# A change to a kernel

A Trainium2 kernel in Tile for eight cores. Each change is traced through the code before it is run; then its result is given, and at the end why.

## The inputs

From the reference program:

~~~python
D_MODEL = 1024
BATCH = 1
SEQ = 2048
DEPTH = 1
HEAD_DIM = 64
N_Q_HEADS = 16
N_KV_HEADS = 4
GROUP = N_Q_HEADS // N_KV_HEADS
ATTN_WIDTH = N_Q_HEADS * HEAD_DIM
KV_WIDTH = N_KV_HEADS * HEAD_DIM
WINDOW = 128
BLOCK = 128
ROT_DIM = HEAD_DIM // 4
ROPE_THETA = 500000.0
NEG_INF = -1e30
LRU_WIDTH = 1024
LRU_BLOCKS = 16
LRU_BLOCK_W = LRU_WIDTH // LRU_BLOCKS
CONV_W = 4
LRU_C = 8.0
MIX_WIDTH = ATTN_WIDTH + LRU_WIDTH
IN_DIM = ATTN_WIDTH + 2 * KV_WIDTH + ATTN_WIDTH + 2 * LRU_WIDTH
SPLITS = tuple(np.cumsum([ATTN_WIDTH, KV_WIDTH, KV_WIDTH, ATTN_WIDTH, LRU_WIDTH]).tolist())
EPS = 1e-6
kernel_name = "hymba_swa_sink_rglru_hybrid"
_drawn_inputs = setup_float32
def setup_float32(seed: int = 0) -> dict:
    key = jax.random.key(0)
    ks = jax.random.split(key, 16)
    f32 = jnp.float32
    x = jax.random.normal(ks[0], (BATCH, SEQ, D_MODEL), f32)
    ln_gain = 1.0 + 0.02 * jax.random.normal(ks[1], (DEPTH, D_MODEL), f32)
    w_in = jax.random.normal(ks[2], (DEPTH, D_MODEL, IN_DIM), f32) * D_MODEL ** -0.5
    sinks = 0.5 * jax.random.normal(ks[3], (DEPTH, N_Q_HEADS), f32)
    conv_w = jax.random.normal(ks[4], (DEPTH, CONV_W, LRU_WIDTH), f32) * CONV_W ** -0.5
    conv_b = 0.02 * jax.random.normal(ks[5], (DEPTH, LRU_WIDTH), f32)
    w_rgate = jax.random.normal(ks[6], (DEPTH, LRU_BLOCKS, LRU_BLOCK_W, LRU_BLOCK_W), f32) * LRU_BLOCK_W ** -0.5
    b_rgate = 0.02 * jax.random.normal(ks[7], (DEPTH, LRU_WIDTH), f32)
    w_igate = jax.random.normal(ks[8], (DEPTH, LRU_BLOCKS, LRU_BLOCK_W, LRU_BLOCK_W), f32) * LRU_BLOCK_W ** -0.5
    b_igate = 0.02 * jax.random.normal(ks[9], (DEPTH, LRU_WIDTH), f32)
    a0 = jax.random.uniform(ks[10], (DEPTH, LRU_WIDTH), f32, 0.9, 0.999)
    sig = a0 ** (1.0 / LRU_C)
    lru_lambda = jnp.log(sig) - jnp.log1p(-sig)
    attn_out_gain = 1.0 + 0.02 * jax.random.normal(ks[11], (DEPTH, ATTN_WIDTH), f32)
    lru_out_gain = 1.0 + 0.02 * jax.random.normal(ks[12], (DEPTH, LRU_WIDTH), f32)
    w_out = jax.random.normal(ks[13], (DEPTH, MIX_WIDTH, D_MODEL), f32) * MIX_WIDTH ** -0.5
    final_gain = 1.0 + 0.02 * jax.random.normal(ks[14], (D_MODEL,), f32)
    return {"x": x, "ln_gain": ln_gain, "w_in": w_in, "sinks": sinks,
            "conv_w": conv_w, "conv_b": conv_b, "w_rgate": w_rgate, "b_rgate": b_rgate,
            "w_igate": w_igate, "b_igate": b_igate, "lru_lambda": lru_lambda,
            "attn_out_gain": attn_out_gain, "lru_out_gain": lru_out_gain,
            "w_out": w_out, "final_gain": final_gain}
def setup_float32(seed=0):
    import zlib
    import numpy as np
    out = dict(_drawn_inputs(seed))
    spreads = {}
    factors = {'sinks': 8.0,
     'b_rgate': 8.0,
     'b_igate': 8.0,
     'attn_out_gain': 5.649,
     'lru_out_gain': 5.897,
     'final_gain': 2.871}
    for name, (base, spread) in spreads.items():
        noise = np.random.default_rng([zlib.crc32(name.encode()), seed]).standard_normal(out[name].shape)
        drawn = base * np.exp(spread * noise) if base else spread * noise
        out[name] = __import__('jax').numpy.asarray(drawn.astype(out[name].dtype))
    for name, factor in factors.items():
        out[name] = (out[name] * factor).astype(out[name].dtype)
    return out
def setup_inputs():
    return {k: jnp.asarray(v).astype(jnp.bfloat16) for k, v in setup_float32(0).items()}
~~~

## The kernel

This version passes the check below. Lines that stand in the diff are not repeated here, as marked.

~~~python
import numpy as np
# ... lines 2 to 7 stand in the diff
F32 = mybir.dt.float32
U16 = mybir.dt.uint16
U32 = mybir.dt.uint32
ACT = mybir.ActivationFunctionType
ALU = mybir.AluOpType
AX = mybir.AxisListType
PSUM = bass.MemoryType.PSUM
NC8 = 8
D = 1024
S = 2048
T = S // NC8
HALO = 128
W = T + HALO
KC = D // 128
QO, KO, VO, GO, XO, LO = 0, 1024, 1280, 1536, 2560, 3584
EPS = 1e-6
NEG = -1e30
BF_NP = ml_dtypes.bfloat16
def input_shard_spec():
    return {}
def _tables():
    pos = np.arange(S, dtype=np.float64)
    inv = 500000.0 ** (-np.arange(0, 16, 2, dtype=np.float64) / 16)
    ang = pos[None, :] * inv[:, None]
    c, s = np.cos(ang), np.sin(ang)
    C = np.ones((64, HALO + S))
    Sn = np.zeros((64, HALO + S))
    C[0:8, HALO:] = c
    C[8:16, HALO:] = c
    Sn[0:8, HALO:] = -s
    Sn[8:16, HALO:] = s
    C = np.concatenate([C, C], 0)
    Sn = np.concatenate([Sn, Sn], 0)
    P = np.zeros((128, 128))
    for b in (0, 64):
        for d in range(8):
            P[b + 8 + d, b + d] = 1.0
            P[b + d, b + 8 + d] = 1.0
    F = np.zeros((NC8, 128, 18), np.float32)
    for p in range(NC8):
        for r in range(NC8):
            F[p, :, r] = 1.0 if r < p else 0.0
            F[p, :, 8 + r] = 0.0 if (r < p) else 1.0
        F[p, :, 8] = 0.0
        F[p, :, 16] = 0.0 if p == 0 else 1.0
        F[p, :, 17] = NEG if p == 0 else 0.0
    return C.astype(BF_NP), Sn.astype(BF_NP), P.astype(BF_NP), F
def kernel(tc, ins, outs):
    nc = tc.nc
    out = outs[0]
    Cn, Sn, Pn, Fn = _tables()
    tC = nc.inline_tensor(Cn, name="tab_cos")
    tS = nc.inline_tensor(Sn, name="tab_sin")
    tP = nc.inline_tensor(Pn, name="tab_perm")
    tF = nc.inline_tensor(Fn, name="tab_flags")
    pid = nc.sync.partition_id()
    V, A, G, PE = nc.vector, nc.scalar, nc.gpsimd, nc.tensor
    win = ins["w_in"][0].rearrange("(k p) n -> p k n", p=128)
    wout = ins["w_out"][0].rearrange("(k p) n -> p k n", p=128)
    x = ins["x"][0]
    groups = [list(range(NC8))]
    with (
        tc.tile_pool(name="const", bufs=1) as cp,
        tc.tile_pool(name="work", bufs=1) as wp,
        tc.tile_pool(name="rot", bufs=2) as rp,
        tc.tile_pool(name="pmm", bufs=3, space=PSUM) as pmm,
        tc.tile_pool(name="pss", bufs=2, space=PSUM) as pss,
        tc.tile_pool(name="ptp", bufs=1, space=PSUM) as ptp,
    ):
        xs = [cp.tile([128, D], BF, name=f"xs{t}") for t in range(3)]
# ... lines 78 to 118 stand in the diff
        nc.sync.dma_start(out=sinT[:], in_=tS[:, bass.ds(pid * T, W)])
# ... lines 120 to 205 stand in the diff
            tr = rp.tile([128, T], F32, name="tr")
# ... lines 207 to 245 stand in the diff
        m2 = flags[:, 8:16].unsqueeze(1).to_broadcast([128, KC, NC8])
        V.tensor_tensor(ca[:], allc[:, :, 0, :].rearrange("p r c -> p c r"), m1, ALU.mult)
        V.tensor_tensor(ca[:], ca[:], m2, ALU.add)
        V.memset(ca[:, :, 0:1], 0.0)
        V.tensor_tensor(ch[:], allc[:, :, 1, :].rearrange("p r c -> p c r"), m1, ALU.mult)
        hs = wp.tile([128, KC, NC8], F32, name="hs")
# ... lines 252 to 264 stand in the diff
            pm = pmm.tile([128, 512], F32, name="mm")
            for k in range(KC):
# ... lines 267 to 273 stand in the diff
            t2 = rp.tile([128, 512], BF, name="qt2")[:, 0:W]
            V.tensor_tensor(t2, pp[:, 0:W], sinT[:], ALU.mult)
            for e in range(2):
                r = slice(e * 64, e * 64 + 64)
                V.tensor_tensor(kT[r, g2 * 2 + e, :], t1[r, :], t2[r, :], ALU.add)
                nc.sync.dma_start(out=kT[64 - e * 64:128 - e * 64, g2 * 2 + e, :], in_=kT[r, g2 * 2 + e, :])
        vv = wp.tile([128, 3, 4, 65], BF, name="vv")
        G.memset(vv[:, :, :, 64:65], 1.0)
        for t in range(3):
            pm = pmm.tile([128, 4, 64], F32, name="mm")
            for k in range(KC):
# ... lines 285 to 292 stand in the diff
                for k in range(KC):
                    PE.matmul(pm[:, j, :], wl[f"q{c // 4}"][:, k, (c % 4) * 128:(c % 4) * 128 + 128], hT[:, k, HALO:W],
# ... lines 295 to 300 stand in the diff
            sb = sinT[:, HALO:W].unsqueeze(1).to_broadcast([128, 2, T])
            t1 = rp.tile([128, 2, T], BF, name="qt1")
            V.tensor_tensor(t1[:], qr[:], cb, ALU.mult)
# ... lines 304 to 398 stand in the diff
~~~

## The check

Each version is built for the chip and then run in the instruction-level simulator with its race detector on. The run must end, and the outputs must be finite and agree with the reference within bounds. A version can fail by a data race, a semaphore race, a deadlock, NaN or inf, wrong values, a read of memory that it has not written, or a refusal by the build. The simulator fills memory that was never written with NaN and refuses most reads of bytes that still belong to an earlier tile. Tile gives a tile its slot at its first write; tiles of one tag take their slots in the order in which the code first writes them, while other ready work may be reordered; a deadlock over slots is found when the kernel is built.

## Change 1, to the kernel above

~~~diff
--- before.py
+++ after.py
@@ -2,6 +2,7 @@
 import ml_dtypes
 import concourse.bass as bass
 import concourse.tile as tile
+from concourse.libnrt import PhysicalAddress, get_dma_mask_from_physical, logical_to_physical_core_id
 from concourse import mybir
 from concourse.masks import make_identity
 BF = mybir.dt.bfloat16
@@ -78,41 +79,34 @@
         nc.sync.dma_start(out=xs[1][:], in_=x[bass.ds(pid * T, 128), :])
         nc.sync.dma_start(out=xs[2][:], in_=x[bass.ds(pid * T + 128, 128), :])
         nc.sync.dma_start(out=xs[0][:], in_=x[bass.ds((pid * T + (S - HALO)) % S, 128), :])
-        flags = cp.tile([128, 18], F32, name="flags")
-        nc.sync.dma_start(out=flags[:], in_=tF[bass.ds(pid, 1), :, :].rearrange("a p n -> (a p) n"))
-        NV = 88
+        grow = cp.tile([8, 128], BF, name="grow")
+        nc.scalar.dma_start(out=grow[:], in_=ins["ln_gain"][0].rearrange("(c p) -> c p", p=128))
+        NV = 80
         vrow = cp.tile([NV, 128], BF, name="vrow")
-        vecs = [("ln_gain", 8), ("conv_b", 8), ("b_rgate", 8), ("b_igate", 8), ("lru_lambda", 8),
-                ("lru_out_gain", 8), ("attn_out_gain", 8)]
         off = {}
         o = 0
-        for n, c in vecs:
-            nc.scalar.dma_start(out=vrow[o:o + c, :], in_=ins[n][0].rearrange("(c p) -> c p", p=128))
+        for n, c in [("conv_b", 8), ("b_rgate", 8), ("b_igate", 8), ("lru_lambda", 8),
+                     ("lru_out_gain", 8), ("attn_out_gain", 8)]:
+            (nc.scalar if o < 24 else nc.gpsimd).dma_start(out=vrow[o:o + c, :], in_=ins[n][0].rearrange("(c p) -> c p", p=128))
             off[n] = o
             o += c
         nc.scalar.dma_start(out=vrow[o:o + 32, :], in_=ins["conv_w"][0].rearrange("t (c p) -> (t c) p", p=128))
         off["conv_w"] = o
-        wrb = cp.tile([128, KC, 128], BF, name="wrb")
-        wib = cp.tile([128, KC, 128], BF, name="wib")
-        G.memset(wrb[:], 0.0)
-        G.memset(wib[:], 0.0)
-        for t, n in ((wrb, "w_rgate"), (wib, "w_igate")):
-            src = ins[n][0].rearrange("(c two) i d -> two i c d", two=2)
-            nc.scalar.dma_start(out=t[0:64, :, 0:64], in_=src[0])
-            nc.scalar.dma_start(out=t[64:128, :, 64:128], in_=src[1])
+        wx = cp.tile([128, KC, D], BF, name="wx")
+        wlr = cp.tile([128, KC, D], BF, name="wlr")
+        for i in range(4):
+            nc.sync.dma_start(out=wx[:, :, i * 256:(i + 1) * 256], in_=win[:, :, XO + i * 256:XO + (i + 1) * 256])
+        flags = cp.tile([128, 18], F32, name="flags")
+        nc.sync.dma_start(out=flags[:], in_=tF[bass.ds(pid, 1), :, :].rearrange("a p n -> (a p) n"))
+        for i in range(2):
+            nc.sync.dma_start(out=wlr[:, :, i * 512:(i + 1) * 512], in_=win[:, :, LO + i * 512:LO + (i + 1) * 512])
         wl = {}
         def load_w(name, c0, cols):
             t = cp.tile([128, KC, cols], BF, name="w_" + name)
             nc.sync.dma_start(out=t[:], in_=win[:, :, c0:c0 + cols])
             wl[name] = t
-        wx = cp.tile([128, KC, D], BF, name="wx")
-        wlr = cp.tile([128, KC, D], BF, name="wlr")
-        for i in range(4):
-            nc.sync.dma_start(out=wx[:, :, i * 256:(i + 1) * 256], in_=win[:, :, XO + i * 256:XO + (i + 1) * 256])
         for i in range(2):
-            nc.sync.dma_start(out=wlr[:, :, i * 512:(i + 1) * 512], in_=win[:, :, LO + i * 512:LO + (i + 1) * 512])
-        perm = cp.tile([128, 128], BF, name="perm")
-        nc.scalar.dma_start(out=perm[:], in_=tP[:, :])
+            load_w(f"g{i}", GO + i * 512, 512)
         cosT = cp.tile([128, W], BF, name="cosT")
         sinT = cp.tile([128, W], BF, name="sinT")
         nc.sync.dma_start(out=cosT[:], in_=tC[:, bass.ds(pid * T, W)])
@@ -120,86 +114,102 @@
         load_w("kv", KO, 512)
         for i in range(2):
             load_w(f"q{i}", QO + i * 512, 512)
-        for i in range(2):
-            load_w(f"g{i}", GO + i * 512, 512)
-        sinkb = cp.tile([128, 16], BF, name="sinkb")
-        nc.scalar.dma_start(out=sinkb[:], in_=ins["sinks"][0].partition_broadcast(128))
-        fgb = cp.tile([128, D], BF, name="fgb")
-        nc.scalar.dma_start(out=fgb[:], in_=ins["final_gain"][:].partition_broadcast(128))
         wo = cp.tile([128, 16, D], BF, name="wo")
         for i in range(4):
             j = (i + 2) % 4
             nc.sync.dma_start(out=wo[:, 4 * j:4 * j + 4, :], in_=wout[:, 4 * j:4 * j + 4, :])
+        warm = cp.tile([128, 512], BF, name="warm")
+        V.memset(warm[:], 0.0)
+        mtmp = cp.tile([128, 128], F32, name="mtmp")
+        V.memset(mtmp[:], 1.0)
+        mcur = cp.tile([128, 128], BF, name="mcur")
+        V.memset(mcur[:], 1.0)
+        mhalf = cp.tile([128, 4], F32, name="mhalf")
+        V.memset(mhalf[:], -0.5)
+        ones = cp.tile([128, 1], BF, name="ones")
+        V.memset(ones[:], 1.0)
+        wrb = cp.tile([128, KC, 128], BF, name="wrb")
+        wib = cp.tile([128, KC, 128], BF, name="wib")
+        V.memset(wrb[:], 0.0)
+        V.memset(wib[:], 0.0)
         ident = cp.tile([128, 128], BF, name="ident")
         make_identity(nc, ident[:])
-        mhalf = cp.tile([128, 4], F32, name="mhalf")
-        G.memset(mhalf[:], -0.5)
-        ones = cp.tile([128, 1], BF, name="ones")
-        G.memset(ones[:], 1.0)
+        for t, n in ((wrb, "w_rgate"), (wib, "w_igate")):
+            src = ins[n][0].rearrange("(c two) i d -> two i c d", two=2)
+            nc.gpsimd.dma_start(out=t[0:64, :, 0:64], in_=src[0])
+            nc.gpsimd.dma_start(out=t[64:128, :, 64:128], in_=src[1])
+        perm = cp.tile([128, 128], BF, name="perm")
+        nc.gpsimd.dma_start(out=perm[:], in_=tP[:, :])
+        sinkb = cp.tile([128, 16], BF, name="sinkb")
+        nc.gpsimd.dma_start(out=sinkb[:], in_=ins["sinks"][0].partition_broadcast(128))
+        fgb = cp.tile([128, D], BF, name="fgb")
+        nc.gpsimd.dma_start(out=fgb[:], in_=ins["final_gain"][:].partition_broadcast(128))
         selm = cp.tile([128, 128], U32, name="selm")
-        mtmp = cp.tile([128, 128], F32, name="mtmp")
-        V.memset(mtmp[:], 1.0)
         G.affine_select(out=mtmp[:], in_=mtmp[:], compare_op=ALU.is_gt, fill=0.0, base=0,
                         pattern=[[1, 128]], channel_multiplier=-1)
-        V.tensor_copy(selm[:], mtmp[:])
-        mcur = cp.tile([128, 128], BF, name="mcur")
-        mprv = cp.tile([128, 128], BF, name="mprv")
-        V.memset(mcur[:], 1.0)
-        V.memset(mprv[:], 1.0)
         G.affine_select(out=mcur[:], in_=mcur[:], compare_op=ALU.is_ge, fill=0.0, base=0,
                         pattern=[[1, 128]], channel_multiplier=-1)
-        G.affine_select(out=mprv[:], in_=mprv[:], compare_op=ALU.is_gt, fill=0.0, base=0,
-                        pattern=[[-1, 128]], channel_multiplier=1)
-        nsink = cp.tile([128, 16], F32, name="nsink")
-        V.tensor_scalar(nsink[:], sinkb[:], -1.0, None, ALU.mult)
+        pw = pmm.tile([128, 512], F32, name="mm")
+        for i in range(10):
+            PE.matmul(pw[:], warm[:, 0:128], warm[:], start=True, stop=True)
+        def expand(dst, srcvec, n):
+            V.tensor_copy(dst[:], srcvec.unsqueeze(2).to_broadcast([128, 8, n]))
+        pv = ptp.tile([128, 8], BF, name="tp")
+        PE.transpose(pv[:], grow[:], ident[0:8, 0:8])
+        gln = cp.tile([128, KC, 128], BF, name="gln")
+        expand(gln, pv[:], 128)
+        hT = cp.tile([128, KC, W], BF, name="hT")
+        ss = cp.tile([128, 3], F32, name="ss")
+        rr = cp.tile([128, 3], F32, name="rr")
+        for t in (1, 2, 0):
+            junk = rp.tile([128, D], BF, name="junk")
+            if t == 2:
+                V.scalar_tensor_tensor(junk[:], xs[t][:], 1.0, xs[t][:], ALU.mult, ALU.mult, accum_out=ss[:, t:t + 1])
+            else:
+                A.activation(junk[:], xs[t][:], ACT.Square, accum_out=ss[:, t:t + 1])
+            G.tensor_scalar(ss[:, t:t + 1], ss[:, t:t + 1], 1.0 / D, EPS, ALU.mult, ALU.add)
+            G.tensor_tensor(rr[:, t:t + 1], ss[:, t:t + 1], mhalf[:, 0:1], ALU.pow)
+            if t == 0:
+                G.tensor_tensor(rr[:, 0:1], rr[:, 0:1], flags[:, 16:17], ALU.mult)
+            h = rp.tile([128, D], BF, name="h")
+            V.tensor_scalar(h[:], xs[t][:], rr[:, t:t + 1], None, ALU.mult)
+            ph = pmm.tile([128, KC, 128], BF, name="mm")
+            for k in range(KC):
+                PE.transpose(ph[:, k, :], h[:, k * 128:(k + 1) * 128], ident[:])
+            V.tensor_tensor(hT[:, :, t * 128:(t + 1) * 128], ph[:], gln[:], ALU.mult)
         pv = ptp.tile([128, NV], BF, name="tp")
         PE.transpose(pv[:], vrow[:], ident[0:NV, 0:NV])
         vec = cp.tile([128, NV], F32, name="vec")
-        V.tensor_copy(vec[:], pv[:])
-        vecb = cp.tile([128, NV], BF, name="vecb")
-        V.tensor_copy(vecb[:], pv[:])
+        A.copy(vec[:], pv[:])
         def vc(name, i):
             return vec[:, off[name] + i: off[name] + i + 1]
         hbr = cp.tile([128, 16], F32, name="hbr")
         V.tensor_scalar(hbr[:], vec[:, off["b_rgate"]:off["b_rgate"] + 16], 0.5, None, ALU.mult)
         sp = cp.tile([128, 8], F32, name="sp")
-        A.activation(sp[:], vec[:, off["lru_lambda"]:off["lru_lambda"] + 8], ACT.Softplus, scale=-1.0)
+        lamv = vec[:, off["lru_lambda"]:off["lru_lambda"] + 8]
+        A.activation(sp[:], lamv, ACT.Softplus, scale=-1.0)
         chn = cp.tile([128, 8], F32, name="chn")
         V.tensor_scalar(chn[:], sp[:], -4.0, None, ALU.mult)
         chp = cp.tile([128, 8], F32, name="chp")
         V.tensor_scalar(chp[:], sp[:], 4.0, None, ALU.mult)
-        hT = cp.tile([128, KC, W], BF, name="hT")
-        ss = cp.tile([128, 3], F32, name="ss")
-        rr = cp.tile([128, 3], F32, name="rr")
-        for t in (1, 2, 0):
-            junk = wp.tile([128, D], BF, name="junk")
-            A.activation(junk[:], xs[t][:], ACT.Square, accum_out=ss[:, t:t + 1])
-            V.tensor_scalar(ss[:, t:t + 1], ss[:, t:t + 1], 1.0 / D, EPS, ALU.mult, ALU.add)
-            G.tensor_tensor(rr[:, t:t + 1], ss[:, t:t + 1], mhalf[:, 0:1], ALU.pow)
-            if t == 0:
-                V.tensor_tensor(rr[:, 0:1], rr[:, 0:1], flags[:, 16:17], ALU.mult)
-            h = rp.tile([128, D], BF, name="h")
-            V.tensor_scalar(h[:], xs[t][:], rr[:, t:t + 1], None, ALU.mult)
-            ph = pss.tile([128, KC, 128], BF, name="s")
-            for k in range(KC):
-                PE.transpose(ph[:, k, :], h[:, k * 128:(k + 1) * 128], ident[:])
-            V.tensor_tensor(hT[:, :, t * 128:(t + 1) * 128], ph[:],
-                            vecb[:, off["ln_gain"]:off["ln_gain"] + 8].unsqueeze(2).to_broadcast([128, 8, 128]), ALU.mult)
         u = wp.tile([128, KC, T], BF, name="u")
         a = wp.tile([128, KC, T], F32, name="a")
         w2 = wp.tile([128, KC, T], F32, name="w2")
         iu = wp.tile([128, KC, T], BF, name="iu")
         sr = wp.tile([128, KC], F32, name="sr")
-        for c in range(KC):
-            pm = pmm.tile([128, 512], F32, name="mm")
-            for k in range(KC):
-                PE.matmul(pm[:, 0:T + 3], wx[:, k, c * 128:c * 128 + 128], hT[:, k, HALO - 3:W],
-                          start=k == 0, stop=k == KC - 1)
-            t0 = rp.tile([128, T], F32, name="cv")
-            A.activation(t0[:], pm[:, 0:T], ACT.Identity, bias=vc("conv_b", c), scale=vc("conv_w", c))
-            for tap in (1, 2, 3):
-                dst = u[:, c, :] if tap == 3 else t0[:]
-                V.scalar_tensor_tensor(dst, pm[:, tap:tap + T], vc("conv_w", tap * 8 + c), t0[:], ALU.mult, ALU.add)
+        def lru_x(P):
+            pm = pss.tile([128, 2, 512], F32, name="s")
+            for j in range(2):
+                c = 2 * P + j
+                for k in range(KC):
+                    PE.matmul(pm[:, j, 0:T + 3], wx[:, k, c * 128:c * 128 + 128], hT[:, k, HALO - 3:W],
+                              start=k == 0, stop=k == KC - 1)
+                t0 = rp.tile([128, T], F32, name="cv")
+                A.activation(t0[:], pm[:, j, 0:T], ACT.Identity, bias=vc("conv_b", c), scale=vc("conv_w", c))
+                for tap in (1, 2, 3):
+                    dst = u[:, c, :] if tap == 3 else t0[:]
+                    V.scalar_tensor_tensor(dst, pm[:, j, tap:tap + T], vc("conv_w", tap * 8 + c), t0[:], ALU.mult, ALU.add)
+        def lru_g(c):
             pg = pmm.tile([128, 2, T], F32, name="mm")
             PE.matmul(pg[:, 0, :], wrb[:, c, :], u[:, c, :], start=True, stop=True)
             PE.matmul(pg[:, 1, :], wib[:, c, :], u[:, c, :], start=True, stop=True)
@@ -207,39 +217,66 @@
             A.activation(tr[:], pg[:, 0, :], ACT.Tanh, bias=hbr[:, c:c + 1], scale=0.5, accum_out=sr[:, c:c + 1])
             ti = rp.tile([128, T], BF, name="ti")
             A.activation(ti[:], pg[:, 1, :], ACT.Tanh, bias=hbr[:, 8 + c:9 + c], scale=0.5)
-            V.scalar_tensor_tensor(iu[:, c, :], ti[:], 1.0, u[:, c, :], ALU.add, ALU.mult)
+            G.tensor_tensor(iu[:, c, :], ti[:], u[:, c, :], ALU.mult)
+            G.tensor_tensor(iu[:, c, :], iu[:, c, :], u[:, c, :], ALU.add)
             A.activation(a[:, c, :], tr[:], ACT.Exp, bias=chn[:, c:c + 1], scale=chn[:, c:c + 1])
             th = rp.tile([128, T], F32, name="th")
             A.activation(th[:], tr[:], ACT.Tanh, bias=chp[:, c:c + 1], scale=chp[:, c:c + 1])
-            a2 = rp.tile([128, T], BF, name="a2")
+            a2 = rp.tile([128, T], F32, name="a2")
             G.tensor_tensor(a2[:], a[:, c, :], a[:, c, :], ALU.mult)
             V.scalar_tensor_tensor(w2[:, c, :], a2[:], 1.0, th[:], ALU.add, ALU.mult)
+        lru_x(0)
+        for P in range(1, 4):
+            lru_x(P)
+            lru_g(2 * P - 2)
+            lru_g(2 * P - 1)
         sgl = wp.tile([128, KC, T], BF, name="sgl")
-        for c2 in range(4):
-            pm = pmm.tile([128, 2, T], F32, name="mm")
-            for j in range(2):
-                c = c2 * 2 + j
+        pl = []
+        for hf in range(2):
+            pm = pss.tile([128, 4, T], F32, name="s")
+            pl.append(pm)
+            for j in range(4):
+                c = hf * 4 + j
                 for k in range(KC):
                     PE.matmul(pm[:, j, :], wlr[:, k, c * 128:c * 128 + 128], hT[:, k, HALO:W],
                               start=k == 0, stop=k == KC - 1)
-            A.activation(sgl[:, 2 * c2:2 * c2 + 2, :], pm[:], ACT.Silu)
-        uu = wp.tile([128, KC, T], F32, name="w2")
-        sq = wp.tile([128, KC, T], BF, name="sq")
-        A.activation(sq[:], w2[:], ACT.Sqrt, scale=0.25)
-        V.tensor_tensor(uu[:], sq[:], iu[:], ALU.mult)
+            if hf == 0:
+                lru_g(6)
+                lru_g(7)
         carry = wp.tile([128, 2, KC], F32, name="carry")
-        for c in range(KC):
-            hl = rp.tile([128, T], F32, name="cv")
-            V.tensor_tensor_scan(hl[:], a[:, c, :], uu[:, c, :], 0.0, ALU.mult, ALU.add)
-            V.tensor_copy(carry[:, 1, c:c + 1], hl[:, T - 1:T])
         tot = wp.tile([128, KC], F32, name="tot")
         V.scalar_tensor_tensor(tot[:], sr[:], float(T), chn[:], ALU.add, ALU.mult)
         A.activation(carry[:, 0, :], tot[:], ACT.Exp)
+        uu = wp.tile([128, KC, T], F32, name="w2")
+        sq = wp.tile([128, KC, T], BF, name="sq")
+        for hf in range(2):
+            s4 = slice(hf * 4, hf * 4 + 4)
+            A.activation(sq[:, s4], w2[:, s4], ACT.Sqrt, scale=0.25)
+            V.tensor_tensor(uu[:, s4], sq[:, s4], iu[:, s4], ALU.mult)
+            for c in range(hf * 4, hf * 4 + 4):
+                hl = rp.tile([128, T], F32, name="cv")
+                V.tensor_tensor_scan(hl[:], a[:, c, :], uu[:, c, :], 0.0, ALU.mult, ALU.add)
+                G.tensor_copy(carry[:, 1, c:c + 1], hl[:, T - 1:T])
+        for hf in range(2):
+            A.activation(sgl[:, hf * 4:hf * 4 + 4, :], pl[hf][:], ACT.Silu)
         allc = wp.tile([128, NC8, 2, KC], F32, name="allc")
         with tc.collective(replica_groups=groups, shared_outs=[allc[:]], sems=1) as cc:
             inc = cc.remote_dma_broadcast_einops(allc[:], carry[:], remote_sem=cc.sems[0],
                                                  repeat="R p a c -> S p R a c")
             cc.wait_inc(cc.sems[0], inc, acquire=[allc[:]])
+        sga = cp.tile([128, 2, D], BF, name="w_sga")
+        for n in range(2):
+            for b in range(2):
+                pm = pmm.tile([128, 512], F32, name="mm")
+                for k in range(KC):
+                    PE.matmul(pm[:], hT[:, k, HALO + b * 128:HALO + (b + 1) * 128], wl[f"g{n}"][:, k, :],
+                              start=k == 0, stop=k == KC - 1)
+                A.activation(sga[:, b, n * 512:(n + 1) * 512], pm[:], ACT.Silu)
+        nsink = cp.tile([128, 16], F32, name="nsink")
+        V.tensor_scalar(nsink[:], sinkb[:], -1.0, None, ALU.mult)
+        V.tensor_copy(selm[:], mtmp[:])
+        gag = cp.tile([128, KC, 128], BF, name="gln")
+        gll = cp.tile([128, KC, 128], BF, name="gll")
         ca = wp.tile([128, KC, NC8], F32, name="ca")
         ch = wp.tile([128, KC, NC8], F32, name="ch")
         m1 = flags[:, 0:8].unsqueeze(1).to_broadcast([128, KC, NC8])
@@ -252,13 +289,15 @@
         V.tensor_tensor_scan(hs[:].rearrange("p c r -> p (c r)"), ca[:].rearrange("p c r -> p (c r)"),
                              ch[:].rearrange("p c r -> p (c r)"), 0.0, ALU.mult, ALU.add)
         ylg = wp.tile([128, KC, T], BF, name="u")
-        h2 = wp.tile([128, KC, T], BF, name="sq")
+        yl = wp.tile([128, KC, T], BF, name="sq")
+        ysq = wp.tile([128, KC, T], BF, name="iu")
         for c in range(KC):
-            V.tensor_tensor_scan(h2[:, c, :], a[:, c, :], uu[:, c, :], hs[:, c, NC8 - 1:NC8], ALU.mult, ALU.add)
-        yl = h2
-        V.tensor_tensor(h2[:], h2[:], sgl[:], ALU.mult)
-        V.tensor_tensor(ylg[:], yl[:], vecb[:, off["lru_out_gain"]:off["lru_out_gain"] + 8].unsqueeze(2).to_broadcast([128, KC, T]), ALU.mult)
-        ysq = wp.tile([128, KC, T], BF, name="iu")
+            V.tensor_tensor_scan(yl[:, c, :], a[:, c, :], uu[:, c, :], hs[:, c, NC8 - 1:NC8], ALU.mult, ALU.add)
+        expand(gll, vec[:, off["lru_out_gain"]:off["lru_out_gain"] + 8], 128)
+        expand(gag, vec[:, off["attn_out_gain"]:off["attn_out_gain"] + 8], 128)
+        V.tensor_tensor(yl[:], yl[:], sgl[:], ALU.mult)
+        V.tensor_tensor(ylg[:].rearrange("p c (b t) -> p c b t", b=2), yl[:].rearrange("p c (b t) -> p c b t", b=2),
+                        gll[:].unsqueeze(2).to_broadcast([128, KC, 2, 128]), ALU.mult)
         G.tensor_tensor(ysq[:], yl[:], yl[:], ALU.mult)
         kT = wp.tile([128, 4, W], BF, name="kT")
         for g2 in range(2):
@@ -267,7 +306,7 @@
                 PE.matmul(pm[:, 0:W], wl["kv"][:, k, g2 * 128:(g2 + 1) * 128], hT[:, k, :], start=k == 0, stop=k == KC - 1)
             kr = rp.tile([128, 512], BF, name="qr")[:, 0:W]
             A.copy(kr, pm[:, 0:W])
-            pp = pmm.tile([128, 512], F32, name="mm")
+            pp = ptp.tile([128, 512], F32, name="tp")
             PE.matmul(pp[:, 0:W], perm[:], kr, start=True, stop=True)
             t1 = rp.tile([128, 512], BF, name="qt1")[:, 0:W]
             V.tensor_tensor(t1, kr, cosT[:], ALU.mult)
@@ -285,8 +324,11 @@
                 PE.matmul(pm[:].rearrange("p g d -> p (g d)"), hT[:, k, t * 128:(t + 1) * 128], wl["kv"][:, k, 256:512],
                           start=k == 0, stop=k == KC - 1)
             A.copy(vv[:, t, :, 0:64], pm[:])
-        qT = wp.tile([128, 8, T], BF, name="qT")
-        for c2 in range(4):
+        vd = wp.tile([128, 2, 4, 65], BF, name="vd")
+        V.tensor_tensor(vd[:], vv[:, 1:3], vv[:, 0:2], ALU.subtract)
+        qT = cp.tile([128, 8, T], BF, name="w_g0")
+        qs = {}
+        def q_mm(c2):
             pm = pmm.tile([128, 2, T], F32, name="mm")
             for j in range(2):
                 c = c2 * 2 + j
@@ -295,6 +337,9 @@
                               start=k == 0, stop=k == KC - 1)
             qr = rp.tile([128, 2, T], BF, name="qr")
             A.copy(qr[:], pm[:])
+            qs[c2] = qr
+        def q_rope(c2):
+            qr = qs[c2]
             pp = pmm.tile([128, 2, T], F32, name="mm")
             PE.matmul(pp[:].rearrange("p j t -> p (j t)"), perm[:], qr[:].rearrange("p j t -> p (j t)"), start=True, stop=True)
             cb = cosT[:, HALO:W].unsqueeze(1).to_broadcast([128, 2, T])
@@ -304,95 +349,163 @@
             t2 = rp.tile([128, 2, T], BF, name="qt2")
             V.tensor_tensor(t2[:], pp[:], sb, ALU.mult)
             V.tensor_tensor(qT[:, c2 * 2: c2 * 2 + 2, :], t1[:], t2[:], ALU.add)
-        sga = cp.tile([128, 2, D], BF, name="w_kv")
-        for n in range(2):
-            for b in range(2):
-                pm = pmm.tile([128, 512], F32, name="mm")
-                for k in range(KC):
-                    PE.matmul(pm[:], hT[:, k, HALO + b * 128:HALO + (b + 1) * 128], wl[f"g{n}"][:, k, :],
-                              start=k == 0, stop=k == KC - 1)
-                A.activation(sga[:, b, n * 512:(n + 1) * 512], pm[:], ACT.Silu)
         selb = selm[:].unsqueeze(1).to_broadcast([128, 4, 128])
         mcb = mcur[:].unsqueeze(1).to_broadcast([128, 4, 128])
-        mpb = mprv[:].unsqueeze(1).to_broadcast([128, 4, 128])
-        ya = wp.tile([128, 2, D], BF, name="ya")
-        yaT = wp.tile([128, 2, 8, 128], BF, name="yaT")
+        ya = wp.tile([128, 2, D], BF, name="w2")
+        yaT = wp.tile([128, 2, 8, 128], BF, name="sgl")
         sa = wp.tile([128, 4], F32, name="sa")
-        for b in range(2):
-            for g in range(4):
-                st = pss.tile([128, 4, 256], F32, name="s")
-                for i in range(4):
-                    r = slice((i // 2) * 64, (i // 2) * 64 + 64)
-                    PE.matmul(st[:, i, :], qT[r, g * 2 + i % 2, b * 128:(b + 1) * 128],
-                              kT[r, g, b * 128:b * 128 + 256], start=True, stop=True)
-                if b == 0:
-                    A.activation(st[:, :, 0:128], st[:, :, 0:128], ACT.Identity, bias=flags[:, 17:18], scale=1.0)
-                V.copy_predicated(st[:, :, 128:256], selb, st[:, :, 0:128])
-                nm = rp.tile([128, 4], F32, name="nm")
-                V.tensor_reduce(nm[:], st[:, :, 128:256], axis=AX.X, op=ALU.max, negate=True)
-                nm2 = nm[:].rearrange("p (e j) -> p e j", e=2)
-                V.scalar_tensor_tensor(nm2, nm2, 0.125, nsink[:, g * 4:g * 4 + 4].rearrange("p (j e) -> p e j", e=2), ALU.mult, ALU.min)
-                es = rp.tile([128, 4], F32, name="es")
-                V.tensor_tensor(es[:].rearrange("p (e j) -> p e j", e=2), nm2, sinkb[:, g * 4:g * 4 + 4].rearrange("p (j e) -> p e j", e=2), ALU.add)
-                A.activation(es[:], es[:], ACT.Exp)
-                pr = rp.tile([128, 4, 128], BF, name="pr")
-                for i in range(4):
-                    A.activation(pr[:, i, :], st[:, i, 128:256], ACT.Exp, bias=nm[:, i:i + 1], scale=0.125)
-                pT = ptp.tile([128, 4, 128], BF, name="tp")
-                for i in range(4):
-                    PE.transpose(pT[:, i, :], pr[:, i, :], ident[:])
-                pc = rp.tile([128, 4, 128], BF, name="pc")
-                pq = rp.tile([128, 4, 128], BF, name="pq")
-                V.tensor_tensor(pc[:], pT[:], mcb, ALU.mult)
-                V.tensor_tensor(pq[:], pT[:], mpb, ALU.mult)
-                po = pmm.tile([128, 4, 65], F32, name="mm")
-                for i in range(4):
-                    PE.matmul(po[:, i, :], pc[:, i, :], vv[:, b + 1, g, :], start=True, stop=False)
-                    PE.matmul(po[:, i, :], pq[:, i, :], vv[:, b, g, :], start=False, stop=True)
-                ri = rp.tile([128, 4], F32, name="ri")
-                V.tensor_tensor(ri[:], po[:, :, 64], es[:], ALU.add)
-                V.reciprocal(ri[:], ri[:])
-                gs = rp.tile([128, 4, 64], BF, name="gs")
-                V.tensor_tensor(gs[:], po[:, :, 0:64], ri[:].unsqueeze(2).to_broadcast([128, 4, 64]), ALU.mult)
-                hv = lambda ap: ap[:, b, g * 256:(g + 1) * 256].rearrange("p (j e d) -> p e j d", e=2, d=64)
-                V.tensor_tensor(hv(ya), gs[:].rearrange("p (e j) d -> p e j d", e=2), hv(sga), ALU.mult)
-            junk = wp.tile([128, D], BF, name="junk")
+        un = {}
+        def att_a(i):
+            b, g = divmod(i, 4)
+            st = pss.tile([128, 4, 256], F32, name="s")
+            for s in range(4):
+                r = slice((s // 2) * 64, (s // 2) * 64 + 64)
+                PE.matmul(st[:, s, :], qT[r, g * 2 + s % 2, b * 128:(b + 1) * 128],
+                          kT[r, g, b * 128:b * 128 + 256], start=True, stop=True)
+            if b == 0:
+                A.activation(st[:, :, 0:128], st[:, :, 0:128], ACT.Identity, bias=flags[:, 17:18], scale=1.0)
+            V.copy_predicated(st[:, :, 128:256], selb, st[:, :, 0:128])
+            nm = rp.tile([128, 4], F32, name="nm")
+            V.tensor_reduce(nm[:], st[:, :, 128:256], axis=AX.X, op=ALU.max, negate=True)
+            nm2 = nm[:].rearrange("p (e j) -> p e j", e=2)
+            V.scalar_tensor_tensor(nm2, nm2, 0.125, nsink[:, g * 4:g * 4 + 4].rearrange("p (j e) -> p e j", e=2), ALU.mult, ALU.min)
+            pr = rp.tile([128, 4, 128], BF, name="pr")
+            for s in range(4):
+                A.activation(pr[:, s, :], st[:, s, 128:256], ACT.Exp, bias=nm[:, s:s + 1], scale=0.125)
+            es = rp.tile([128, 4], F32, name="es")
+            G.tensor_tensor(es[:].rearrange("p (e j) -> p e j", e=2), nm2, sinkb[:, g * 4:g * 4 + 4].rearrange("p (j e) -> p e j", e=2), ALU.add)
+            A.activation(es[:], es[:], ACT.Exp)
+            un[i] = (pr, es)
+        def att_c(i):
+            pr, es = un[i]
+            pT = ptp.tile([128, 4, 128], BF, name="tp")
+            for s in range(4):
+                PE.transpose(pT[:, s, :], pr[:, s, :], ident[:])
+            pa = rp.tile([128, 4, 128], BF, name="pa")
+            pc = rp.tile([128, 4, 128], BF, name="pc")
+            A.copy(pa[:], pT[:])
+            V.tensor_tensor(pc[:], pT[:], mcb, ALU.mult)
+            un[i] = (pa, pc, es)
+        def att_d(i):
+            b, g = divmod(i, 4)
+            pa, pc, es = un[i]
+            po = pmm.tile([128, 4, 65], F32, name="mm")
+            for s in range(4):
+                PE.matmul(po[:, s, :], pa[:, s, :], vv[:, b, g, :], start=True, stop=False)
+                PE.matmul(po[:, s, :], pc[:, s, :], vd[:, b, g, :], start=False, stop=True)
+            ri = rp.tile([128, 4], F32, name="ri")
+            V.tensor_tensor(ri[:], po[:, :, 64], es[:], ALU.add)
+            V.reciprocal(ri[:], ri[:])
+            gs = rp.tile([128, 4, 64], BF, name="gs")
+            V.tensor_tensor(gs[:], po[:, :, 0:64], ri[:].unsqueeze(2).to_broadcast([128, 4, 64]), ALU.mult)
+            hv = lambda ap: ap[:, b, g * 256:(g + 1) * 256].rearrange("p (j e d) -> p e j d", e=2, d=64)
+            V.tensor_tensor(hv(ya), gs[:].rearrange("p (e j) d -> p e j d", e=2), hv(sga), ALU.mult)
+        acc = wp.tile([128, 2, D], F32, name="a")
+        fin = cp.tile([128, 2, D], BF, name="w_g1")
+        every = [cp.tile([128, NC8, D], BF, name="wx"), cp.tile([128, NC8, D], BF, name="wlr")]
+        fs = wp.tile([128, 4], F32, name="fs")
+        sl = wp.tile([128, 2], F32, name="sl")
+        def rstd(dst, src):
+            G.tensor_scalar(dst, src, 1.0 / D, EPS, ALU.mult, ALU.add)
+            G.tensor_tensor(dst, dst, mhalf[:, 0:1], ALU.pow)
+        def lru_stat(b):
+            ps = ptp.tile([128, 4], F32, name="tp")
+            for c in range(KC):
+                PE.matmul(ps[:, 0:1], ysq[:, c, b * 128:(b + 1) * 128], ones[:], start=c == 0, stop=c == KC - 1)
+            V.tensor_copy(sl[:, b:b + 1], ps[:, 0:1])
+            rstd(sl[:, b:b + 1], sl[:, b:b + 1])
+        def lru_out(b, n):
+            cs = slice(n * 512, (n + 1) * 512)
+            pm = pmm.tile([128, 512], F32, name="mm")
+            for c in range(KC):
+                PE.matmul(pm[:], ylg[:, c, b * 128:(b + 1) * 128], wo[:, 8 + c, cs], start=c == 0, stop=c == KC - 1)
+            V.scalar_tensor_tensor(acc[:, b, cs], pm[:], sl[:, b:b + 1], xs[1 + b][:, cs], ALU.mult, ALU.add)
+        def ya_t(b):
+            junk = rp.tile([128, D], BF, name="junk")
             A.activation(junk[:], ya[:, b, :], ACT.Square, accum_out=sa[:, b:b + 1])
             pt2 = ptp.tile([128, 8, 128], BF, name="tp")
             for c in range(8):
                 PE.transpose(pt2[:, c, :], ya[:, b, c * 128:(c + 1) * 128], ident[:])
-            V.tensor_tensor(yaT[:, b], pt2[:],
-                            vecb[:, off["attn_out_gain"]:off["attn_out_gain"] + 8].unsqueeze(2).to_broadcast([128, 8, 128]), ALU.mult)
-        acc = wp.tile([128, 2, D], F32, name="a")
-        fin = wp.tile([128, 2, D], BF, name="qT")
-        every = [cp.tile([128, NC8, D], BF, name="wx"), cp.tile([128, NC8, D], BF, name="wlr")]
-        fs = wp.tile([128, 2], F32, name="fs")
-        for b in range(2):
-            ps = pmm.tile([128, 4], F32, name="mm")
+            V.tensor_tensor(yaT[:, b], pt2[:], gag[:], ALU.mult)
+            rstd(sa[:, b:b + 1], sa[:, b:b + 1])
+        def att_out(b, n):
+            cs = slice(n * 512, (n + 1) * 512)
+            pm = pmm.tile([128, 512], F32, name="mm")
             for c in range(KC):
-                PE.matmul(ps[:, 0:1], ysq[:, c, b * 128:(b + 1) * 128], ones[:], start=c == 0, stop=c == KC - 1)
-            V.tensor_copy(sa[:, 2 + b:3 + b], ps[:, 0:1])
-            s2 = rp.tile([128, 2], F32, name="s2")
-            V.tensor_scalar(s2[:, 0:1], sa[:, 2 + b:3 + b], 1.0 / D, EPS, ALU.mult, ALU.add)
-            G.tensor_tensor(s2[:, 0:1], s2[:, 0:1], mhalf[:, 0:1], ALU.pow)
+                PE.matmul(pm[:], yaT[:, b, c, :], wo[:, c, cs], start=c == 0, stop=c == KC - 1)
+            V.scalar_tensor_tensor(acc[:, b, cs], pm[:], sa[:, b:b + 1], acc[:, b, cs], ALU.mult, ALU.add)
+            junk = rp.tile([128, D], BF, name="junk")
+            A.activation(junk[:, 0:512], acc[:, b, cs], ACT.Square, accum_out=fs[:, 2 * b + n:2 * b + n + 1])
+        def final(b, cc):
+            fb = fs[:, 2 * b:2 * b + 1]
+            V.tensor_tensor(fb, fb, fs[:, 2 * b + 1:2 * b + 2], ALU.add)
+            rstd(fb, fb)
             for n in range(2):
-                pm = pmm.tile([128, 512], F32, name="mm")
-                for c in range(KC):
-                    PE.matmul(pm[:], ylg[:, c, b * 128:(b + 1) * 128], wo[:, 8 + c, n * 512:(n + 1) * 512], start=c == 0, stop=c == KC - 1)
-                V.scalar_tensor_tensor(acc[:, b, n * 512:(n + 1) * 512], pm[:], s2[:, 0:1], xs[1 + b][:, n * 512:(n + 1) * 512], ALU.mult, ALU.add)
-            V.tensor_scalar(s2[:, 1:2], sa[:, b:b + 1], 1.0 / D, EPS, ALU.mult, ALU.add)
-            G.tensor_tensor(s2[:, 1:2], s2[:, 1:2], mhalf[:, 0:1], ALU.pow)
-            for n in range(2):
-                pm = pmm.tile([128, 512], F32, name="mm")
-                for c in range(KC):
-                    PE.matmul(pm[:], yaT[:, b, c, :], wo[:, c, n * 512:(n + 1) * 512], start=c == 0, stop=c == KC - 1)
-                V.scalar_tensor_tensor(acc[:, b, n * 512:(n + 1) * 512], pm[:], s2[:, 1:2], acc[:, b, n * 512:(n + 1) * 512], ALU.mult, ALU.add)
-            junk = wp.tile([128, D], BF, name="junk")
-            A.activation(junk[:], acc[:, b, :], ACT.Square, accum_out=fs[:, b:b + 1])
-            V.tensor_scalar(fs[:, b:b + 1], fs[:, b:b + 1], 1.0 / D, EPS, ALU.mult, ALU.add)
-            G.tensor_tensor(fs[:, b:b + 1], fs[:, b:b + 1], mhalf[:, 0:1], ALU.pow)
-            V.scalar_tensor_tensor(fin[:, b, :], acc[:, b, :], fs[:, b:b + 1], fgb[:], ALU.mult, ALU.mult)
-            with tc.collective(replica_groups=groups, shared_outs=[every[b][:]], sems=1) as cc:
-                inc = cc.remote_dma_broadcast_einops(every[b][:], fin[:, b, :], remote_sem=cc.sems[0], repeat="R p f -> S p R f")
-                cc.wait_inc(cc.sems[0], inc, acquire=[every[b][:]])
-            nc.sync.dma_start(out=out[0].rearrange("(r t p) f -> t p r f", r=NC8, t=2, p=128)[b], in_=every[b][:])
+                cs = slice(n * 512, (n + 1) * 512)
+                V.scalar_tensor_tensor(fin[:, b, cs], acc[:, b, cs], fb, fgb[:, cs], ALU.mult, ALU.mult)
+            send(cc, b)
+            nc.sync.dma_start(out=out[0][b * 128:(b + 1) * 128, :], in_=fin[:, b, :])
+            with tc.If(pid == 0):
+                nc.sync.dma_start(out=out[0].rearrange("(r t p) f -> t p r f", r=NC8, t=2, p=128)[b][:, 1:8, :], in_=every[b][:, 1:8, :])
+        def send(cc, b):
+            for arm in tc.SwitchCoreId([mybir.EngineType.Pool], n=256):
+                nid = arm.node_id_4 & 1
+                me = arm.logical % 8
+                first = arm.logical - me
+                ph = [logical_to_physical_core_id(first + r, nid, trn_type="TRN2") for r in range(8)]
+                if me:
+                    pa = PhysicalAddress.from_phys(ph[0])
+                    cc.remote_dma(every[b][:, me, :], fin[:, b, :], remote_sem=cc.sems[b], pid=pa.pnc,
+                                  routing_id=pa.rid, dma_engine_mask=get_dma_mask_from_physical(ph[me], ph[0]))
+                else:
+                    if b == 0:
+                        cc.wait_entry_barrier(synchronizes=[every[0][:], every[1][:]])
+                    inc = sum(bin(get_dma_mask_from_physical(ph[r], ph[0])).count("1") for r in range(1, 8))
+                    cc.wait_inc(cc.sems[b], inc, acquire=[every[b][:]])
+        q_mm(0)
+        q_mm(1)
+        q_rope(0)
+        att_a(0)
+        lru_stat(0)
+        lru_stat(1)
+        with tc.collective(replica_groups=groups, shared_outs=[every[0][:], every[1][:]], sems=2) as cc:
+            q_rope(1)
+            q_mm(2)
+            att_a(1)
+            att_c(0)
+            q_rope(2)
+            q_mm(3)
+            att_d(0)
+            att_a(2)
+            att_c(1)
+            q_rope(3)
+            lru_out(0, 0)
+            att_d(1)
+            att_a(3)
+            att_c(2)
+            lru_out(0, 1)
+            att_d(2)
+            att_a(4)
+            att_c(3)
+            lru_out(1, 0)
+            att_d(3)
+            att_a(5)
+            att_c(4)
+            ya_t(0)
+            lru_out(1, 1)
+            att_d(4)
+            att_a(6)
+            att_c(5)
+            att_out(0, 0)
+            att_d(5)
+            att_a(7)
+            att_c(6)
+            att_out(0, 1)
+            att_d(6)
+            att_c(7)
+            att_d(7)
+            final(0, cc)
+            ya_t(1)
+            att_out(1, 0)
+            att_out(1, 1)
+            final(1, cc)
~~~

### Trace

1. The hunks, in order.
- Imports gain three `libnrt` names.
- Loads: `ln_gain` goes to a new `grow` [8,128]; `NV` becomes 80; the load order changes and some loads move to `nc.gpsimd`.
- Constants: `warm` and ten dummy matmuls on tag `mm`; `gln`; memsets move to V; `mprv` and `vecb` go.
- Norm: V computes one square sum, G the rstd, and `ph` moves from `s` to `mm`.
- LRU: `lru_x` uses `s` tiles of [128,2,512], `lru_g` trails it, `pl` holds two `s` tiles, and `a2` becomes F32.
- `uu` (tag `w2`) is written by halves; `sga` moves to `w_sga`; `gag` takes tag `gln`; `gll` is new; `ysq` takes tag `iu`.
- `pp` of K moves to `tp`; `vd` is new; `qT` takes `w_g0`.
- Attention is pipelined as `att_a`/`att_c`/`att_d`; `ya` takes `w2`, `yaT` takes `sgl`, `fin` takes `w_g1`.
- The two final broadcasts become one collective with two semaphores that gathers on core 0 only.

2. Vector rows. `off`: conv_b 0, b_rgate 8, b_igate 16, lru_lambda 24, lru_out_gain 32, attn_out_gain 40, conv_w 48 to 79. That is 80 rows. The slice `off["b_rgate"]:off["b_rgate"] + 16` covers 8 to 23, both gate biases. All rows are written before `PE.transpose(pv[:], vrow[:], ...)`. `grow` has its own 8x8 identity. Both transposes write even counts of 2-byte elements, which the Trainium skill's PSUM page requires for each element to land at its address. This closes.

3. PSUM. `mm`: 3 x 2 KiB = 3 banks. `s`: [128,2,512] F32 and [128,4,256] F32 are 4 KiB, two slots, 4 banks. `tp`: `pp` [128,512] F32, 1 bank. The total is 8 of 8.

4. SBUF bytes per partition, padded to 32.
- const: xs 6144, grow and vrow 512, wx and wlr 32768, flags 96, five 8192 weights 40960, cos/sin 1536, wo 32768, warm 1024, mtmp 512, mcur 256, mhalf and ones 64, wrb/wib 4096, ident and perm 512, sinkb 32, fgb 2048, selm 512, gln 2048, hT 6144, ss/rr 64, vec 320, hbr 64, sp/chn/chp 96, w_sga 4096, nsink 64, gll 2048. Sum 138784.
- work: u 4096, a 8192, w2 8192, iu, sgl, sq 12288, small ones 1408, kT 3072, vv 1568, vd 1056, sa/fs/sl 96. Sum 39968.
- rot: 15456 per set (junk, h 4096; cv, tr, th, a2 4096; ti 512; qr, qt1, qt2 3072; pr, pa, pc 3072; gs 512; nm, es, ri 96), twice 30912.
- Total 209664. The Trainium skill's SBUF page gives about 208 KiB usable. The rest is about 3,200 bytes. It fits.

5. Does `uu` deadlock on `w2`? `uu[:, s4]` of hf=0 is the first write of the new `w2` tile, with one slot, while `A.activation(sq[:, s4], w2[:, s4], ACT.Sqrt...)` of hf=1 still reads the old tile and is written later. That Sqrt needs `w2` columns 4 to 7 (from `lru_g` 4 to 7, all earlier) and `sq`, whose slot is held since hf=0. It needs nothing of `uu`. ACT can run it while V waits, so there is a delay and no cycle.

6. `s` slots. `lru_x(0..3)` take 0,1,0,1; `pl[0]` takes 0 and `pl[1]` takes 1. `att_a(0)` takes slot 0 after the first Silu. Silu waits on matmuls only, so no later `s` tile is needed to free an earlier one. Closed.

7. Rotating pairs.
- `qr`: two live after `q_mm(0)`, `q_mm(1)`; `q_rope(0)` frees one before `q_mm(2)`, `q_rope(1)` before `q_mm(3)`.
- `pr`: a0, a1, c0, a2, c1: never over two.
- `es`, live from a to d: a2 needs es0, freed by `att_d(0)`, which precedes it; a4 needs es2, freed by `att_d(2)`; a7 needs es5, freed by `att_d(5)`, which precedes it.
- `pa`, `pc`: c0, d0, c1, d1; fine.
`att_a(1)` reads `qT` 2 and 3, from `q_rope(1)`; `att_a(3)` reads 6 and 7, from `q_rope(3)`. Both come earlier.

8. Tag hand-over. `qT` on `w_g0` and `fin` on `w_g1` follow the `sga` matmuls. `acc` on `a` follows the `yl` scans; so does `ya` on `w2`. `yaT` on `sgl` follows `yl*sgl`. `gag` on `gln` follows the three `hT` products. No writer sits before a needed reader's chain.

9. Attention algebra. Before: pc·v[b+1] + pq·v[b] with complementary masks q>=k and k>q. Now pa·v[b] + pc·(v[b+1]−v[b]), equal in exact terms. Column 64 of `vd` is 1−1=0, so the denominator is the sum of `pa`, which is right. Core 0's first block gets NEG in the previous half, so its weights are 0. The bf16 rounding of `vd` is about 2^-9 of a difference; small.

10. Accumulation flags. In `att_d` each s opens and closes before the next; a later `start=True` clears bits, not data. `pl` and `lru_x` groups run one after another likewise. `pw` is written ten times and read by nobody.

11. Operand legality. Every new G operand (`ss`, `rr`, `iu`, `hl`, `es`, `sa`, `sl`, `fs` among them) is in SBUF, so the ban on GpSimd in PSUM is kept. V takes one PSUM input at a time in `hT`, `pc`, `gs`, `acc`. Accumulators `ss`, `fs`, `sa` are F32. The V form `scalar_tensor_tensor(..., accum_out=ss[:, t:t + 1])` must sum; the Trainium skill does not say which reduction it takes, which stays a small doubt.

12. The final gather. Does any core wait on a core that waits on it? Cores 1 to 7 send `fin[:, b, :]` to slot `me` of core 0; only core 0 runs `wait_inc`. Peers wait for readiness, signalled once `wx` and `wlr` are free, long before. Core 0 calls `wait_entry_barrier` once, at b=0. Each b has its own `cc.sems[b]`, so increments of the second half cannot satisfy the first wait. The count sums mask popcounts over r=1..7, using the same function and order `(ph[r], ph[0])` as the sender's `(ph[me], ph[0])`. Consistent, provided a send increments once per engine in the mask; the library's body is left out.

13. Reads of `every`: `[:, 1:8, :]` under `tc.If(pid == 0)`, after the wait with `acquire=[every[b][:]]`. Slot 0 is never written and never read. Rows of r=0 come from `out[0][b * 128:(b + 1) * 128, :]`, which matches r=0, t=b. Disjoint from the r=1..7 rows, so no overlapping writes in core 0's `out`.

14. On cores 1 to 7 that same unguarded store puts their own rows at 0 to 255 and leaves the rest unwritten. If their copies of `out` were judged, values would fail. The printed check speaks of the outputs without naming a core; the old code filled every core's copy. This is the largest open point, not a proven fault.

15. Weighing. Slots, space, banks and tags close. The riskiest new access is the read of `every[b][:, 1:8, :]`, closed by `cc.wait_inc(cc.sems[b], inc, acquire=[every[b][:]])`. The remaining doubts are which copies of `out` count (F) and the semaphore count or barrier handling (C or D). No certain fault is found; a pass is forecast.

Verdict before the run: it passes the check (chance of passing: 76 in 100).

### Result

The version passed the check.

## Why change 1 passed

A near version read memory that it had not written, or went out of bounds:

~~~text
concourse.bass_interp.WorkerFailure: Worker process crashed during simulation: 2 (exit code 1), 7 (exit code 1), 8 (exit code 1)
Worker 2 raised RuntimeError: Attempt to read data for sbuf tensor wx_765 (id: 133) accessed memory that's potentially conflicting with
- wx_130 (line 95, id: 11)
(The other workers' errors are in this exception's `raised`, and on stderr.)
~~~

From that version to this one:

~~~diff
--- before.py
+++ after.py
@@ -446,5 +446,6 @@
             send(cc, b)
             nc.sync.dma_start(out=out[0][b * 128:(b + 1) * 128, :], in_=fin[:, b, :])
-            nc.sync.dma_start(out=out[0].rearrange("(r t p) f -> t p r f", r=NC8, t=2, p=128)[b][:, 1:8, :], in_=every[b][:, 1:8, :])
+            with tc.If(pid == 0):
+                nc.sync.dma_start(out=out[0].rearrange("(r t p) f -> t p r f", r=NC8, t=2, p=128)[b][:, 1:8, :], in_=every[b][:, 1:8, :])
         def send(cc, b):
             for arm in tc.SwitchCoreId([mybir.EngineType.Pool], n=256):
~~~

It could most easily have broken at the read of `every[b][:, 1:8, :]`. Both `every` tiles reuse the tags `wx` and `wlr`. Only core 0 gets data in them, because each sender's `cc.remote_dma(every[b][:, me, :], ...)` targets `ph[0]`. On cores 1 to 7 nothing writes the tile, so its bytes are still the old weights.

The line that keeps it right is `with tc.If(pid == 0):` around the store. On core 0, `cc.wait_inc(cc.sems[b], inc, acquire=[every[b][:]])` orders the later read of slots 1 to 7 after the announced count. That call only declares a count, so it could not give the other cores data.

The near version differs only by the missing `tc.If`. Its message reads "Attempt to read data for sbuf tensor wx_765" conflicting with `wx_130` of line 95. Line 95 makes the `wx` weights, and the only other tile of that name is `every[0]`, so the read is of the new tile and the bytes are the old weights. The deciding rule, the refusal to read bytes of an earlier tile, comes from the check's description and the message. Slot 0 is neither written nor read. Core 0's own rows come from `fin` by the unguarded store, and slots 1 to 7 match the seven senders.

On a chip. No chip run of this version is shown, and a pass in the simulator leaves that open.

The trace in hindsight. The forecast was right. Step 13 decided it: it quotes `tc.If(pid == 0)` for the read of slots 1 to 7, the slots that step 12 gives to the seven senders. It does not say what the guard prevents, and step 15 credits only `cc.wait_inc(...)`. The near version kept that line and still failed, so the guard was the missing half of the reason. So step 15's statement that `cc.wait_inc(...)` closes this access holds for core 0 only. Step 1 also lists `ysq` on tag `iu` among the changes, although the old code already used that tag. The sums of step 4 (209664 bytes, about 3,200 left) recount.

The result settles step 14: the unwritten rows on cores 1 to 7 do not fail this check. It also settles the simulated semaphore count of step 12 and the `accum_out` reduction of step 11. Step 12 rested on the library's body, which is left out, and on an assumption of one increment per engine in the mask.

To carry over. When a broadcast to all cores becomes a gather onto one, check that every read of the gathered tile runs only on the receiving core: elsewhere a reused tag still holds the earlier tile's bytes, and a declared wait does not change that.
